# A change to a kernel

A Trainium2 kernel in Tile for eight cores. Each change is traced through the code before it is run; then its result is given, and at the end why.

## The inputs

From the reference program:

~~~python
D_MODEL = 1024
BATCH = 1
SEQ = 256
DEPTH = 2
GRID_W = 64
MLSTM_HEADS = 4
MLSTM_HD = 128
MLSTM_W = MLSTM_HEADS * MLSTM_HD
MLSTM_CHUNK = 64
CONV_W = 5
ATTN_HEADS = 8
KV_HEADS = 2
ATTN_HD = 64
ATTN_W = ATTN_HEADS * ATTN_HD
KV_W = KV_HEADS * ATTN_HD
Q_BLOCK = 128
ROPE_BASE = 10000.0
N_GROUPS = 4
EXPERTS_PER_GROUP = 8
N_EXPERTS = N_GROUPS * EXPERTS_PER_GROUP
TOP_K = 2
EXPERT_HIDDEN = 512
NORM_EPS = 1e-6
SPLIT_SIZES = (MLSTM_W, MLSTM_W, MLSTM_W, MLSTM_W, 4 * MLSTM_HEADS, ATTN_W, KV_W, KV_W, D_MODEL, D_MODEL)
IN_W = sum(SPLIT_SIZES)
kernel_name = 'hybrid_mlstm_gqa_hmoe_encoder'
~~~

The reference program's inputs, by name, type and shape, before any split over the cores:

~~~text
x: bfloat16 [1, 256, 1024]
c: bfloat16 [1, 1024]
w_ada: bfloat16 [2, 1024, 6144]
b_ada: bfloat16 [2, 6144]
norm1_g: bfloat16 [2, 1024]
w_in: bfloat16 [2, 1024, 4880]
b_in: bfloat16 [2, 4880]
conv_w: bfloat16 [2, 5, 1, 1024]
conv_b: bfloat16 [2, 1024]
mlstm_norm_g: bfloat16 [2, 512]
q_norm_g: bfloat16 [2, 64]
k_norm_g: bfloat16 [2, 64]
w_branch_m: bfloat16 [2, 512, 1024]
w_branch_a: bfloat16 [2, 512, 1024]
w_out: bfloat16 [2, 1024, 1024]
norm2_g: bfloat16 [2, 1024]
w_router_group: bfloat16 [2, 1024, 4]
b_router_group: bfloat16 [2, 4]
w_router_expert: bfloat16 [2, 1024, 32]
b_router_expert: bfloat16 [2, 32]
w_gate: bfloat16 [2, 32, 1024, 512]
w_up: bfloat16 [2, 32, 1024, 512]
w_down: bfloat16 [2, 32, 512, 1024]
final_norm_g: bfloat16 [1024]
~~~

## The kernel

This version passes the check below. Parts that the changes do not touch are left out, as marked.

~~~python
import numpy as np
import ml_dtypes
from concourse import mybir
import concourse.bass as bass
BF = mybir.dt.bfloat16
F32 = mybir.dt.float32
I32 = mybir.dt.int32
A = mybir.ActivationFunctionType
O = mybir.AluOpType
X = mybir.AxisListType.X
G8 = [list(range(8))]
AX = ("core_a", "core_b", "hbm")
# ... lines 13 to 23 stand in the diff
    return {
        "x": (None, None, AX),
        "norm1_g": (None, AX),
        "norm2_g": (None, AX),
        "final_norm_g": (AX,),
        "w_branch_m": (None, None, AX),
        "w_branch_a": (None, None, AX),
        "w_out": (None, None, AX),
# ... lines 32 to 46 left out
    S = np.concatenate([-np.sin(angr), np.sin(angr), -np.sin(angc), np.sin(angc)], 1)
# ... lines 48 to 65 left out
def kernel(tc, ins, outs):
    nc = tc.nc
    V, S, P, T = nc.vector, nc.scalar, nc.gpsimd, nc.tensor
    cf_n, cb_n, pf_n, mk_n = _tables()
    cf_d, cb_d, pf_d, mk_d = [nc.inline_tensor(a, name=n) for a, n in ((cf_n, "t_cf"), (cb_n, "t_cb"), (pf_n, "t_pf"), (mk_n, "t_mk"))]
    sp = nc.sync
    pid = sp.partition_id()
# ... lines 73 to 78 left out
    def mm(out, lhsT, rhs, start, stop):
        T.matmul(out, lhsT, rhs, start=start, stop=stop)
    with tc.sbuf_pool(name="sb", bufs=1) as sb, tc.sbuf_pool(name="wk", bufs=1) as wk, \
            tc.sbuf_pool(name="wm", bufs=12) as wmp, tc.psum_pool(name="ps", bufs=8) as psp:
        _n = [0]
        def ps(shape, dtype=F32):
            _n[0] += 1
            return psp.tile(shape, dtype, name="p%d" % _n[0], tag="bank")
        def pt(n, name, r=None):
            f = wt([128, n // 2] if r is None else [128, r, n // 2], F32, name)
            return f, f[:].bitcast(BF)
        def st(shape, dtype, name):
            return sb.tile(shape, dtype, name=name)
        def wt(shape, dtype, name):
            _n[0] += 1
            return wk.tile(shape, dtype, name="%s_%d" % (name, _n[0]), tag=TAG.get(name, name))
# ... lines 95 to 100 left out
        xt = wt([128, 2, 128], BF, "xt")
        rows = st([36, 128], BF, "rows")
        rowl = st([15, 128], BF, "rowl")
        rowb = st([1, 2, NA], BF, "rowb")
# ... lines 105 to 108 left out
        win, wbm, wba, wo, wmt = {}, {}, {}, {}, {}
        ad = S.dma_start
        gd_ = P.dma_start
        mhalf = st([128, 8], F32, "mhalf")
        V.memset(mhalf[:], -0.5)
# ... lines 114 to 120 stand in the diff
        ad(out=xt[:], in_=ins["x"][0].rearrange("(t p) f -> p t f", p=128))
        S.activation(th8[:], mhalf[:], A.Tanh)
        ad(out=rowa[2:3, :], in_=ins["norm1_g"][0:1, :])
        ad(out=rowa[0:2, :], in_=ins["b_ada"].rearrange("l (m d) -> m l d", m=6)[0:2, 0, bass.ds(apid * 128, 128)])
        for m in range(2):
            sp.dma_start(out=wada[:, :, m, :],
                         in_=ins["w_ada"][0, :, bass.ds(pid * 128 + m * 1024, 128)].rearrange("(k p) f -> p k f", p=128))
        sp.dma_start(out=cf[:, 0:256], in_=cf_d[:, 0:256])
        sp.dma_start(out=qkg[:, :, 0:64], in_=ins["q_norm_g"][:, :].unsqueeze(0))
        sp.dma_start(out=qkg[:, :, 64:128], in_=ins["k_norm_g"][:, :].unsqueeze(0))
        gh_, gk_ = gpid // 2, gpid // 4
        d = 0
        for off, n in ((2064 + gpid * 64, 64), (2576 + gk_ * 64, 64), (2704 + gk_ * 64, 64), (2048, 16), (1024 + gh_ * 128, 128)):
            gd_(out=rowb[:, :, d:d + n], in_=bin_[:, bass.ds(off, n)].unsqueeze(0))
            d += n
        for i, off in enumerate((gh_ * 128, 512 + gh_ * 128, 1536 + gh_ * 128, 2832 + gpid * 128, 3856 + gpid * 128)):
            gd_(out=rows[26 + 2 * i:28 + 2 * i, :], in_=bin_[:, bass.ds(off, 128)])
        def conv_loads():
            for i in range(2):
                gd_(out=rows[2 + 12 * i:12 + 12 * i, :], in_=ins["conv_w"][:, :, 0, bass.ds(gh_ * 128 + 512 * i, 128)].rearrange("l j d -> (l j) d"))
                gd_(out=rows[12 + 12 * i:14 + 12 * i, :], in_=ins["conv_b"][:, bass.ds(gh_ * 128 + 512 * i, 128)])
            gd_(out=rows[0:2, :], in_=ins["mlstm_norm_g"][:, bass.ds(gh_ * 128, 128)])
        def load_win(l, a, b):
            d = 0
            hp, kp = pid // 2, pid // 4
            for i, (off, n) in enumerate(((2064 + pid * 64, 64), (2576 + kp * 64, 64), (2704 + kp * 64, 64), (2048, 16),
                           (1024 + hp * 128, 128), (hp * 128, 128), (512 + hp * 128, 128), (1536 + hp * 128, 128),
                           (2832 + pid * 128, 128), (3856 + pid * 128, 128))):
                if a <= i < b:
                    sp.dma_start(out=win[l][:, :, d:d + n],
                                 in_=ins["w_in"][l, :, bass.ds(off, n)].rearrange("(k p) f -> p k f", p=128))
                d += n
        win[0] = wt([128, 8, NW], BF, "win")
        load_win(0, 0, 5)
        conv_loads()
        wad2 = wmp.tile([128, 8, 512], BF, name="wad2", tag="wm")
        wad1 = []
# ... lines 158 to 164 stand in the diff
                        sp.dma_start(out=ws[e][:].rearrange("p (k h) f -> p k h f", h=2)[:, k:k + 2, h, :],
                                     in_=ins["w_down"][l, e].rearrange("(k p) (h f) -> p k h f", p=128, h=2)[:, k:k + 2, h, :])
            for e in range(4):
                wmt[l, 2, e] = ws[e]
# ... lines 169 to 196 stand in the diff
            nm = ("w_gate", "w_up", "w_down")[kind]
# ... lines 198 to 204 stand in the diff
                    src = src.rearrange("(k p) (h f) -> p k h f", p=128, h=2)
                    for k in range(4):
                        sp.dma_start(out=w[:, 2 * k:2 * k + 2, :], in_=src[:, k])
                else:
                    src = src.rearrange("(k p) f -> p k f", p=128)
                    for a, b in ((0, 1), (1, 3), (3, 4), (4, 5), (5, 7), (7, 8)):
                        sp.dma_start(out=w[:, a:b, :], in_=src[:, a:b, :])
                wmt[l, kind, e] = w
# ... lines 213 to 220 left out
        S.activation(th8[:], c8[:, 0:8], A.Tanh, scale=0.5)
# ... lines 222 to 241 left out
        def mods(ws, out, bias):
            mods_ev(*mods_mm(ws), out, bias)
# ... lines 244 to 254 left out
        def allgather(pairs, mid=None):
            with tc.collective(replica_groups=G8, shared_outs=[o[:] for o, _, _ in pairs], sems=len(pairs)) as cc:
                incs = []
                for (o, i, pat), sm in zip(pairs, cc.sems):
                    incs.append(cc.remote_dma_broadcast_einops(o[:], i[:], remote_sem=sm, repeat=pat))
                if mid is not None:
                    mid()
                for (o, i, pat), sm, inc in zip(pairs, cc.sems, incs):
                    cc.wait_inc(sm, inc, acquire=[o[:]])
# ... lines 264 to 268 left out
        def warm(src, n, w=512):
            p = ps([128, 512])
            for i in range(n):
                mm(p[:, 0:w], identb, src[:, 0:w], True, True)
        def weave(chains, known={}):
            free, done, now, ask, live, need, last = {}, dict(known), {}, {}, 0, set(), {}
            for i, g in enumerate(chains):
                now[i], ask[i] = 0.0, next(g, None)
            while any(a is not None for a in ask.values()):
                best = None
                for i, a in ask.items():
                    if a is None:
                        continue
                    if a[0] in ("bank", "free", "set"):
                        best = (-1.0, i, 0.0)
                        break
                    if i in need and live >= 8:
                        continue
                    if any(n not in done for n in a[2:]):
                        continue
                    t = max([now[i] + (0.0 if last.get(i) == a[0] == "T" else LAT.get(last.get(i), 0.0)), free.get(a[0], 0.0)] + [done[n] for n in a[2:]])
                    if best is None or t < best[0] - 0.05:
                        best = (t, i, t)
                _, i, t = best
                a = ask[i]
                if a[0] == "set":
                    done[a[1]] = now[i] + LAT.get(last.get(i), 0.0)
                elif a[0] == "free":
                    live -= 1
                elif a[0] == "bank":
                    need.add(i)
                else:
                    if i in need:
                        need.discard(i)
                        live += 1
                    free[a[0]] = t + a[1]
                    now[i], last[i] = t + a[1], a[0]
                ask[i] = next(chains[i], None)
        colv = st([128, 51], F32, "colv")
        prep = {}
        mall = st([128, 2, 48], F32, "mall")
        sh1 = st([128, 8, 2], BF, "sh1")
        tsum = st([128, 2, 2], F32, "tsum")
        sel = st([36, 2, 10], BF, "sel")
# ... lines 313 to 337 left out
        def consts(l, shv, shc):
            w = win[l]
            pcb = ps([128, 512])
            for k in range(8):
                for h in range(2):
                    mm(pcb[:, 0:NA], shc(k, h).to_broadcast([128, 128]), w[:, k, 0:NA], k == 0 and h == 0, False)
            mm(pcb[:, 0:NA], onesb[0:1, :], rowb[0:1, l, :], False, True)
            return pcb
        def consts_ev(pcb):
            cbc = wt([128, NA], F32, "cbc")
            S.copy(cbc[:], pcb[:, 0:NA])
            return cbc
        def tap_sums():
# ... lines 351 to 373 stand in the diff
            s2 = wt([128, 8, 2], BF, "s2")
            V.tensor_copy(s2[:, :, 0], sh2)
            V.tensor_tensor(s2[:, :, 1], sh2, s2[:, :, 0], O.subtract)
# ... lines 377 to 383 left out
        def pick(l, lo_, hi_):
# ... lines 385 to 388 left out
            V.tensor_reduce(modt[:, l, lo_:hi_], tmp[:], X, O.add)
        def send_x(l, xs, mid=None):
            n = 518 if l == 0 else 516
            pay_, pay = pt(n, "pay0")
# ... lines 393 to 395 left out
            S.activation(sq[:], xs[:], A.Square)
# ... lines 397 to 403 left out
            ev_, ev = pt(n, "ev0", 8)
            allgather([(ev_, pay_, "R p f -> S p R f")], mid and (lambda: mid(pay)))
            dln = wt([128, 1], F32, "dln")
            S.activation(dln[:], pay[:, 0:1], A.Softplus)
            return ev, pay
        def layer(l, xs, ev, pre):
            w = win[l]
            tap = lambda i, j: colv[:, 17 + 12 * i + 5 * l + j:18 + 12 * i + 5 * l + j]
            def projT(j):
                p = ps([128, 256])
                for k in range(8):
                    for h in range(2):
                        mm(p[:], w[:, k, NA + 128 * j:NA + 128 * j + 128], ev[:, k, h * 256:(h + 1) * 256],
# ... lines 417 to 426 stand in the diff
            def c_g(j):
                yield "bank",
                p = ps([128, 256])
                yield from col_steps(p[:], j, lambda k, h: ev[:, k, h * 256:(h + 1) * 256], 256, 4, "qh", "vm", "tho")
                tmp = wt([128, 256], F32, "tg%d" % j)
# ... lines 432 to 438 stand in the diff
            def c_mods():
                yield "bank",
                yield "T", .85, "ct", "xa"
# ... lines 442 to 444 left out
                V.tensor_copy(colv[:, 0:15], pm[:, 256:271])
                mods_ev(pm, n, paym[:, 256:264].bitcast(F32), colv[:, 0:4])
                yield "free",
            def c_rstd():
                ss = wt([128, 2], F32, "ss")
                yield "V", .09
                V.tensor_reduce(ss[:], ev[:, :, 512:516].bitcast(F32).rearrange("p r t -> p t r"), X, O.add)
# ... lines 452 to 457 left out
                st_["rstd"] = rstd
                yield "set", "rstd"
# ... lines 460 to 464 left out
                rbs = wt([128, 256], F32, "rbs")
# ... lines 466 to 485 left out
            def c_tok():
# ... lines 487 to 489 left out
                if l == 0:
# ... lines 491 to 496 left out
                    yield "free",
                else:
                    st_["cbc"] = pre[0]
                    yield "set", "cc"
                yield "set", "cbc"
                for t in range(2):
                    yield "V", .35, "rstd"
                    V.scalar_tensor_tensor(xa[:, t, 0:208], pa[:, t, :], st_["rstd"][:, t:t + 1], st_["cbc"][:, 0:208], O.mult, O.add)
                yield "free",
                yield "set", "xa"
            def c_const():
                if l == 0:
                    yield "bank",
                    yield "T", .2, "cc"
                    pcv = ps([128, 512])
                    mm(pcv[:, 15:51], rows[:], identb[0:36, 0:36], True, True)
                    yield "V", .12, "xa"
                    V.tensor_copy(colv[:, 15:51], pcv[:, 15:51])
                    yield "free",
                    yield "V", .3
                    tap_sums()
# ... lines 518 to 531 stand in the diff
                yield "S", .1, "xa"
                S.activation(sp_[:].unsqueeze(3), gx[:, :, :, 1, bass.ds(ahp, 1)], A.Softplus, scale=-1.0)
                st_["sp"] = sp_
                yield "set", "sp0"
                gi = wt([128, 2, 2], F32, "gi")
                yield "S", .1
                S.copy(gi[:].unsqueeze(3), gx[:, :, :, 0, bass.ds(ahp, 1)])
                yield "bank",
                yield "T", .95
# ... lines 541 to 549 left out
                yield "bank",
                yield "T", 1.2
# ... lines 552 to 595 left out
                V.tensor_tensor(kp[:, 2:258], p[:], st_["rbs"][:], O.mult)
# ... lines 597 to 613 left out
            def c_q():
# ... lines 615 to 619 left out
                V.tensor_tensor(qp[:, bass.ds(4 - vhalf * 4, 132)], p[:], st_["rbs"][:, bass.ds(vhalf * 124, 132)], O.mult)
# ... lines 621 to 631 left out
                S.activation(th[:], acc[:], A.Tanh, scale=0.5)
                yield "V", .2
                V.scalar_tensor_tensor(acc[:], th[:], 1.0, acc[:], O.add, O.mult)
                st_["qh"] = acc
                yield "set", "qh"
            def c_v():
                yield "bank",
                pv_ = ps([128, 2, NA - 208])
                yield from tok_steps(pv_, 208, NA, "xa", "ct")
                for t in range(2):
                    yield "V", .26
                    V.scalar_tensor_tensor(xa[:, t, 208:NA], pv_[:, t, :], st_["rstd"][:, t:t + 1], st_["cbc"][:, 208:NA], O.mult, O.add)
                yield "free",
                yield "set", "vm"
            def c_o():
                yield "bank",
                pmo = ps([128, 128])
                yield from col_steps(pmo[:], 2, lambda k, h: ev[:, k, bass.ds(thalf * 128 + h * 256, 128)], 128, 2, "xa", "ct")
                mo = wt([128, 128], F32, "mo")
                yield "V", .2, "rbs"
# ... lines 652 to 658 stand in the diff
            def c_attn():
                xq = xa[:, :, 0:128]
                sqa = wt([128, 2, 128], F32, "sqa")
                yield "S", .31, "xa"
                S.activation(sqa[:], xq, A.Square)
                ssq = wt([128, 4], F32, "ssq")
                yield "V", .34
                V.tensor_reduce(ssq[:], sqa[:].rearrange("p t (a f) -> p (t a) f", f=64), X, O.add)
# ... lines 667 to 671 left out
                st_["rq"] = rq
                yield "set", "rq"
            def c_prep():
                if l == 0:
                    yield "bank",
                    yield "T", .2
# ... lines 678 to 684 left out
            def c_rope():
# ... lines 686 to 689 left out
                rb = wt([128, 2, 128], F32, "rb")
# ... lines 691 to 696 left out
                ra = wt([128, 2, 128], F32, "ra")
# ... lines 698 to 701 left out
                ro = wt([128, 2, 2, 64], F32, "ro")
# ... lines 703 to 770 left out
            def c_mix():
# ... lines 772 to 789 left out
                At = wt([128, 256], F32, "At")
# ... lines 791 to 820 left out
                yield "free",
# ... lines 822 to 824 left out
                yield "free",
# ... lines 826 to 828 left out
                yield "V", .2, "tho"
                V.scalar_tensor_tensor(hs[:], st_["tho"][:], 1.0, hs[:], O.add, O.mult)
                yield "bank",
                yield "T", .3
# ... lines 833 to 837 left out
                yield "free",
                yield "S", .2
                S.copy(paym[:, 0:128], hn[:])
# ... lines 841 to 846 stand in the diff
                evy = wt([128, 4 * (256 + 264)], F32, "evy")
                eva_ = evy[:, 0:1024].rearrange("p (r f) -> p r f", r=8)
                evm_ = evy[:, 1024:1024 + 4 * ne].rearrange("p (r f) -> p r f", r=8)
                eva, evm = eva_.bitcast(BF), evm_.bitcast(BF)
# ... lines 851 to 857 stand in the diff
                    mm(pa_[:], wba[l][:, r, :], eva[:, r, :], r == 0, r == 7)
                mg = wt([128, 256], F32, "mg")
                V.scalar_tensor_tensor(mg[:], sg[4][:], 1.0, pa_[:], O.add, O.mult)
                pm_ = ps([128, 2, 128])
                for r in range(4):
                    for h in range(2):
                        mm(pm_[:], wbm[l][:, r, :], evm[:, 2 * r:2 * r + 2, h * 128:(h + 1) * 128],
                           r == 0 and h == 0, r == 3 and h == 1)
                mg2 = wt([128, 256], F32, "mg2")
                V.scalar_tensor_tensor(mg2[:], sg[3][:], 1.0, pm_[:].rearrange("p a b -> p (a b)"), O.add, O.mult)
                V.tensor_tensor(mg[:], mg[:], mg2[:], O.add)
                n2 = 512
                pay2_, pay2 = pt(n2, "pay2")
# ... lines 871 to 877 stand in the diff
                    pick(0, 2, 6)
                    V.scalar_tensor_tensor(G[:, 0, 1:2], modt[:, 0, 4:5], 1.0, colv[:, 12:13], O.add, O.mult)
                crb = router_consts(l)
                gh = wt([128, 1], F32, "gh")
                V.tensor_scalar(gh[:], modt[:, l, 2:3], 0.5, None, O.mult)
                warm(pay2, 16 if l == 0 else 20, 256)
                po = ps([128, 256])
# ... lines 885 to 893 stand in the diff
                V.tensor_scalar(u2[:], xm[:], G[:, l, 1:2], None, O.mult)
                sq = wt([128, 256], F32, "sq")
                S.activation(sq[:], xm[:], A.Square)
# ... lines 897 to 926 stand in the diff
                rsqrt(rs2[:], ms2[:], 2)
                ri2 = wt([128, 2], F32, "ri2")
                V.tensor_tensor(ri2[:], ms2[:], rs2[:], O.mult)
                lg = wt([128, 2, 36], F32, "lg")
                for t in range(2):
                    V.scalar_tensor_tensor(lg[:, t, :], ls[:, t, 0:36], rs2[:, t:t + 1], crb[:], O.mult, O.add)
                gm = wt([128, 2], F32, "gm")
                V.tensor_reduce(gm[:], lg[:, :, 0:4], X, O.max)
# ... lines 935 to 939 left out
                S.activation(ge[:], gd[:], A.Exp)
# ... lines 941 to 962 left out
                cw = wt([128, 2, 4], F32, "cw")
# ... lines 964 to 977 left out
                def count():
# ... lines 979 to 982 left out
                    V.tensor_reduce(cmx[:], pcn[:], X, O.max)
# ... lines 984 to 987 left out
                    V.tensor_reduce(no[:], ov[:], X, O.add)
# ... lines 989 to 993 left out
                ED = F32 if l == 0 else BF
                rsrc = wt([128, 8, 256], ED, "rsrc")
                moeb = wt([128, 2, 2048], BF, "moeb")
                xg = moeb[:, 0].rearrange("p (h k f) -> p h k f", h=2, k=8)
                rw = moeb[:, 1].rearrange("p (h f) -> p h f", h=2)
                te = lambda a: a.rearrange("p t e -> p (t e)").unsqueeze(2).to_broadcast([128, 8, 32])
                flat = lambda a: a.rearrange("p t (e j) -> p (t e) j", j=32)
                evw_ = wt([128, 8, 6], F32, "evw")
                nis = []
                def expert_pass(first):
                    ohb = wt([128, 2, 128], BF, "ohb")
                    V.tensor_tensor(flat(ohb[:]), iota.unsqueeze(1).to_broadcast([128, 8, 32]), te(pos[:]), O.is_equal)
                    ohri = wt([128, 2, 128], F32, "ohri")
                    V.tensor_tensor(ohri[:], ohb[:], ri2[:].unsqueeze(2).to_broadcast([128, 2, 128]), O.mult)
                    if first:
                        nis.append(count())
# ... lines 1010 to 1018 stand in the diff
                    for t in range(2):
                        mm(prr[:], onesf, ohri[:, t, :], t == 0, t == 1)
                    rrow = wt([128, 128], F32, "rrow")
                    S.copy(rrow[:], prr[:])
# ... lines 1023 to 1025 left out
                    for t in range(2):
                        mm(pw[:, 1:2], ohri[:, t, :], onesf[:, 0:1], t == 0, t == 1)
                    xps = {}
                    for k in range(0, 8, 2):
                        if nh == 1:
                            for k_ in (k, k + 1):
                                V.scalar_tensor_tensor(xg[:, 0, k_, :], rrow[:], sh2[:, k_:k_ + 1], pxg[k_ // 4][:, k_ % 4, :], O.mult, O.add)
# ... lines 1033 to 1035 left out
                        for k_ in (k, k + 1):
                            V.scalar_tensor_tensor(xp[:, k_ % 4, :], rrow[:], sh2[:, k_:k_ + 1], pxg[k_ // 4][:, k_ % 4, :], O.mult, O.add)
                        S.copy(xg[:, 0, k:k + 2, :], xp[:, k % 4:k % 4 + 2, :])
# ... lines 1039 to 1048 left out
                    for kind, pp_ in ((0, pg_), (1, pu_)):
                        for k in range(8):
                            for h in range(nh):
                                for e in range(4):
                                    T.matmul(pp_[32 * e:32 * e + 32, :], xg[:, h, k, 32 * e:32 * e + 32], wmt[l, kind, e][:, k, :],
                                             start=(k == 0 and h == 0), stop=(k == 7 and h == nh - 1), tile_position=(0, 32 * e))
                    if first:
                        weights()
                    ohw = wt([128, 2, 128], F32, "ohw")
# ... lines 1058 to 1065 stand in the diff
                    poT = ps([128, 2, 128], BF)
                    for t in range(2):
                        T.transpose(poT[:, t, :], ohb[:, t, :], identb)
                    for t in range(2):
                        mm(pw[:, 0:1], ohw[:, t, :], onesf[:, 0:1], t == 0, t == 1)
# ... lines 1071 to 1073 left out
                    for hf in range(2):
                        V.tensor_tensor(tha[:, hf * 256:hf * 256 + 256], tha[:, hf * 256:hf * 256 + 256], pu_[:, hf * 256:hf * 256 + 256], O.mult)
                        pat.append(ps([128, 2, 128]))
                        for f in range(2):
                            T.transpose(pat[hf][:, f, :], tha[:, (2 * hf + f) * 128:(2 * hf + f + 1) * 128], identf)
                        S.copy(at[:, 0, 2 * hf:2 * hf + 2], pat[hf][:])
                    if nh == 2:
                        for hf in range(2):
                            V.tensor_tensor(at[:, 1, 2 * hf:2 * hf + 2], pat[hf][:], at[:, 0, 2 * hf:2 * hf + 2], O.subtract)
# ... lines 1083 to 1092 stand in the diff
                            k = q * 2 + kk
                            for h in range(nh):
                                mm(pcb_[:, kk, :], rw[:, h, k * 128:(k + 1) * 128], ohT[:], h == 0, h == nh - 1)
                        if not first:
                            V.tensor_tensor(rsrc[:, 2 * q:2 * q + 2, :], rsrc[:, 2 * q:2 * q + 2, :], pcb_[:], O.add)
                        elif q == 3:
                            V.tensor_copy(rsrc[:, 7, :], pcb_[:, 1])
                            S.copy(rsrc[:, 6, :], pcb_[:, 0])
                        elif q % 2 == 0:
                            S.copy(rsrc[:, 2 * q:2 * q + 2, :], pcb_[:])
                        else:
                            V.tensor_copy(rsrc[:, 2 * q:2 * q + 2, :], pcb_[:])
                    for q in range(4):
                        pd = ps([128, 256])
                        for f in range(4):
                            for h in range(nh):
                                for e in range(4):
                                    T.matmul(pd[32 * e:32 * e + 32, :], at[:, h, f, 32 * e:32 * e + 32],
                                             wmt[l, 2, e][:, 2 * f + q // 2, (q % 2) * 256:(q % 2) * 256 + 256],
                                             start=(f == 0 and h == 0), stop=(f == 3 and h == nh - 1), tile_position=(0, 32 * e))
                        S.activation(rw[:, 0, q * 256:(q + 1) * 256], pd[:], A.Identity, scale=wrow[:])
                        if nh == 2:
                            V.scalar_tensor_tensor(rw[:, 1, q * 256:(q + 1) * 256], pd[:], wrow[:], rw[:, 0, q * 256:(q + 1) * 256],
                                                   O.mult, O.subtract)
                        if q > 0:
                            combine(q - 1)
                    combine(3)
                expert_pass(True)
                ni = nis[0]
                nreg = nc.values_load(ni[0:1, 0:1], min_val=0, max_val=8)
                with tc.For_i(0, nreg):
                    V.tensor_scalar(pos[:], pos[:], -32.0, None, O.add)
# ... lines 1125 to 1135 stand in the diff
                pick(1, 0, 6)
                for i in range(2):
                    V.scalar_tensor_tensor(G[:, 1, i:i + 1], modt[:, 1, 3 * i + 1:3 * i + 2], 1.0, colv[:, 11 + 2 * i:12 + 2 * i], O.add, O.mult)
                V.tensor_copy(sh1[:, :, 0], mall[:, 1, 0:8])
                V.tensor_tensor(sh1[:, :, 1], mall[:, 1, 0:8], sh1[:, :, 0], O.subtract)
                nxt = consts(1, None, lambda k, h: sh1[:, k, h:h + 1])
            if l == 1:
                return (rdst, hv, modt[:, l, 5:6], xm), None
            y = wt([128, 256], F32, "y")
            for h in hv:
                V.tensor_reduce(y[:, h], rdst[:, :, h].rearrange("p r f -> p f r"), X, O.add)
# ... lines 1147 to 1149 left out
        def late_loads():
            gd_(out=rowl[0:4, :], in_=ins["b_ada"][0, bass.ds(2048 + gpid * 512, 512)].rearrange("(m d) -> m d", d=128))
            gd_(out=rowl[4:10, :], in_=ins["b_ada"][1, bass.ds(gpid * 768, 768)].rearrange("(m d) -> m d", d=128))
            gd_(out=rowl[10:12, :], in_=ins["norm1_g"][:, :])
            gd_(out=rowl[12:14, :], in_=ins["norm2_g"][:, :])
            gd_(out=rowl[14:15, :], in_=ins["final_norm_g"][:].unsqueeze(0))
            sp.dma_start(out=br[:, :, 0:4], in_=ins["b_router_group"][:, :].unsqueeze(0))
            sp.dma_start(out=br[:, :, 4:36], in_=ins["b_router_expert"][:, :].unsqueeze(0))
            for l in range(2):
                sp.dma_start(out=wr[:, l, :, 0:4], in_=ins["w_router_group"][l].rearrange("(k p) f -> p k f", p=128))
                sp.dma_start(out=wr[:, l, :, 4:36], in_=ins["w_router_expert"][l].rearrange("(k p) f -> p k f", p=128))
            sp.dma_start(out=wrs[:, :, 0:4], in_=ins["w_router_group"][:, bass.ds(pid * 128, 128), :].rearrange("l p f -> p l f"))
            sp.dma_start(out=wrs[:, :, 4:36], in_=ins["w_router_expert"][:, bass.ds(pid * 128, 128), :].rearrange("l p f -> p l f"))
        def after_send(pay):
            gate(win[0][0:1, 0, NA:NA + 1], pay[0:1, 256:257])
            load_win(0, 5, 7)
            sp.dma_start(out=cf[:, 256:], in_=cf_d[:, 256:])
            sp.dma_start(out=mk[:], in_=mk_d[bass.ds(pid, 1), :, :].rearrange("a p f -> (a p) f"))
            sp.dma_start(out=pf[:], in_=pf_d[bass.ds(pid, 1), :, :].rearrange("a p f -> (a p) f"))
            load_win(0, 7, 10)
            load_ada0()
            load_proj(0)
            late_loads()
            warm(pay, 9)
            warm(pay, 4, 256)
        ev, pay = send_x(0, xs, after_send)
        first.__exit__(None, None, None)
# ... lines 1177 to 1183 stand in the diff
        payf_, payf = pt(264, "payf", None)
        evf_ = wt([128, 2, 8, 66], F32, "evf")
        evf = evf_[:].bitcast(BF)
# ... lines 1187 to 1189 left out
        ob = wt([128, 2, 8, 128], BF, "ob")
        with tc.manual_schedule(engines=ORD):
            for t, h in enumerate(hv):
                V.tensor_reduce(y[:, h], rdst[:, :, h].rearrange("p r f -> p f r"), X, O.add)
                V.scalar_tensor_tensor(xn[:, h], y[:, h], g2, xm[:, h], O.mult, O.add)
                S.activation(sq[:, h], xn[:, h], A.Square)
                V.tensor_scalar(xf[:, h], xn[:, h], colv[:, 14:15], None, O.mult)
                mm(pq[:, t:t + 1], sq[:, h], onesf[:, 0:1], True, True)
                T.transpose(pf_t[:, t, :], xf[:, h], identf)
                S.copy(payf[:, t * 132 + 128:t * 132 + 130].bitcast(F32), pq[:, t:t + 1])
                S.copy(payf[:, t * 132:t * 132 + 128], pf_t[:, t])
            sl = [slice(t * 66, t * 66 + 65) for t in range(2)]
            with tc.collective(replica_groups=G8, shared_outs=[evf_[:, t, :, 0:65] for t in range(2)], sems=2) as cc:
                incs = [cc.remote_dma_broadcast_einops(evf_[:, t, :, 0:65], payf_[:, sl[t]], remote_sem=cc.sems[t], repeat="R p f -> S p R f")
                        for t in range(2)]
                for t in range(2):
                    cc.wait_inc(cc.sems[t], incs[t], acquire=[evf_[:, t, :, 0:65]])
# ... lines 1207 to 1215 left out
~~~

## The check

Each version is built for the chip and then run in the instruction-level simulator with its race detector on. The run must end, and the outputs must be finite and agree with the reference within bounds. A version can fail by a data race, a semaphore race, a deadlock, NaN or inf, wrong values, a read of memory that it has not written, or a refusal by the build. The simulator fills memory that was never written with NaN and refuses most reads of bytes that still belong to an earlier tile. Tile gives a tile its slot at its first write; tiles of one tag take their slots in the order in which the code first writes them, while other ready work may be reordered; a deadlock over slots is found when the kernel is built.

## Change 1, to the kernel above

~~~diff
--- before.py
+++ after.py
@@ -13,11 +13,11 @@
 EPS = 1e-6
 CT = .00045
 LAT = {"T": .21, "V": .13, "S": .13, "P": .1}
-ORD = {mybir.EngineType.PE, mybir.EngineType.DVE, mybir.EngineType.Activation, mybir.EngineType.Pool}
+ORD = {mybir.EngineType.PE, mybir.EngineType.DVE, mybir.EngineType.Activation, mybir.EngineType.Pool, mybir.EngineType.SP}
 NA = 336
 NW = NA + 640
 TAG = {a: g.split()[0] for g in (
-    "ev0 ev3 rdst", "evy rsrc ob wad1b", "ev2 evf moeb", "pay0 pay3 payf", "dg th1 uh xt", "sqa ro oh mg2", "ra At ohw", "rb vm ohri",
+    "ev0 ev3 rdst", "evy rsrc ob", "ev2 evf moeb", "pay0 pay3 payf", "dg th1 uh xt", "sqa ro oh mg2", "ra At ohw", "rb vm ohri",
     "paya pay2", "acc1 tg4", "AT u", "mo mg sq", "du PT", "W tha", "Pm at",
     "acc0 ohb", "th0 ohT", "hl0 rrow", "xs0 xs2", "xp0 qkp") for a in g.split()}
 def input_shard_spec():
@@ -114,7 +114,7 @@
         th8 = st([128, 8], F32, "th8")
         wada = wt([128, 8, 2, 128], BF, "wada")
         bin_ = ins["b_in"]
-        first = tc.manual_schedule(engines=ORD | {mybir.EngineType.SP})
+        first = tc.manual_schedule(engines=ORD)
         first.__enter__()
         ad(out=cb[:], in_=cb_d[:, :])
         ad(out=crow[:], in_=ins["c"].rearrange("o (k p) -> (o k) p", p=128))
@@ -158,7 +158,7 @@
         def load_down(l, after):
             ws = [wmp.tile([128, 8, 512], BF, name="wm_%d_2_%d" % (l, e), tag="wm") for e in range(4)]
             if after is not None:
-                gate(ws[0][0:1, 0, 0:1], after)
+                gate(ws[0][0:1, :, 0], after)
             for h in range(2):
                 for e in range(4):
                     for k in range(0, 4, 2):
@@ -169,28 +169,23 @@
         def load_ada0():
             for k in range(0, 8, 2):
                 sp.dma_start(out=wad2[:, k:k + 2, :], in_=ins["w_ada"][0, k * 128:k * 128 + 256, bass.ds(2048 + pid * 512, 512)].rearrange("(k p) f -> p k f", p=128))
-        def load_ada1(part, after=None):
-            if part == 0:
-                wad1.append(wk.tile([128, 8, 256], BF, name="wad1a", tag="wada"))
-            else:
-                wad1.append(wt([128, 8, 512], BF, "wad1b"))
-            if after is not None:
-                gate(wad1[part][0:1, 0, 0:1], after)
-            off, n = ((0, 256), (256, 512))[part]
-            for k in range(0, 8, 2):
-                sp.dma_start(out=wad1[part][:, k:k + 2, :], in_=ins["w_ada"][1, k * 128:k * 128 + 256, bass.ds(pid * 768 + off, n)]
-                             .rearrange("(k p) f -> p k f", p=128))
+        def load_ada1():
+            for part, tag in enumerate(("wada", "wad1", "wp")):
+                t = wk.tile([128, 8, 256], BF, name="wad1%d" % part, tag=tag)
+                for k in range(0, 8, 2):
+                    sp.dma_start(out=t[:, k:k + 2, :], in_=ins["w_ada"][1, k * 128:k * 128 + 256, bass.ds(pid * 768 + 256 * part, 256)]
+                                 .rearrange("(k p) f -> p k f", p=128))
+                wad1.append((t, 2))
         def load_proj(l, after=None):
-            wbm[l] = wt([128, 4, 128], BF, "wbm")
-            wba[l] = wt([128, 8, 128], BF, "wba")
-            wo[l] = wt([128, 8, 128], BF, "wo")
+            wp = wt([128, 20, 128], BF, "wp")
+            wbm[l], wba[l], wo[l] = wp[:, 0:4], wp[:, 4:12], wp[:, 12:20]
             if after is not None:
                 for t_ in (wbm, wba, wo):
-                    gate(t_[l][0:1, 0, 0:1], after)
+                    gate(t_[l][:, 0, 0:8], after)
             for h in range(2):
                 sp.dma_start(out=wba[l][64 * h:64 * h + 64], in_=ins["w_branch_a"][l].rearrange("(k p) f -> p k f", p=64))
-            sp.dma_start(out=wbm[l][:], in_=ins["w_branch_m"][l].rearrange("(k p) f -> p k f", p=128))
-            sp.dma_start(out=wo[l][:], in_=ins["w_out"][l].rearrange("(k p) f -> p k f", p=128))
+            sp.dma_start(out=wbm[l], in_=ins["w_branch_m"][l].rearrange("(k p) f -> p k f", p=128))
+            sp.dma_start(out=wo[l], in_=ins["w_out"][l].rearrange("(k p) f -> p k f", p=128))
         def gate(tile_ap, after):
             V.tensor_copy(tile_ap, after)
         def load_moe(l, kind, es, after=None):
@@ -198,7 +193,7 @@
             for e in es:
                 w = wmp.tile([128, 8, 512], BF, name="wm_%d_%d_%d" % (l, kind, e), tag="wm")
                 if after is not None:
-                    gate(w[0:1, 0, 0:1], after)
+                    gate(w[0:1, :, 0], after)
                     after = None
                 src = ins[nm][l, e]
                 if kind == 2:
@@ -351,23 +346,27 @@
             for l in range(2):
                 for i in range(2):
                     V.tensor_reduce(tsum[:, l, i:i + 1], colv[:, 17 + 12 * i + 5 * l:22 + 12 * i + 5 * l], X, O.add)
-        def consts2(l, shv):
+        def consts2(l, shv, j0, j1):
             w = win[l]
             pst = ps([128, 512])
-            mm(pst[:, 0:10], rows[:], sel[:, l], True, False)
+            mm(pst[:, 2 * j0:2 * j1], rows[:], sel[:, l, 2 * j0:2 * j1], True, False)
             for k in range(8):
-                for j in range(5):
-                    mm(pst[:, 2 * j:2 * j + 2], w[:, k, NA + 128 * j:NA + 128 * j + 128], shv(k), False, k == 7 and j == 4)
+                for j in range(j0, j1):
+                    mm(pst[:, 2 * j:2 * j + 2], w[:, k, NA + 128 * j:NA + 128 * j + 128], shv(k), False, k == 7 and j == j1 - 1)
             return pst
-        def consts2_ev(l, pst):
-            ct = wt([128, 5], F32, "ct")
-            V.tensor_reduce(ct[:], pst[:, 0:10].rearrange("p (n two) -> p n two", two=2), X, O.add)
+        def consts2_ev(l, pst, j0, j1):
+            ct = wt([128, 5], F32, "ct%d" % j0)
+            V.tensor_reduce(ct[:, j0:j1], pst[:, 2 * j0:2 * j1].rearrange("p (n two) -> p n two", two=2), X, O.add)
+            return ct
+        def conv_bias(l, ct):
             cvb = wt([128, 2], F32, "cvb")
             for i in range(2):
                 S.activation(cvb[:, i:i + 1], ct[:, i:i + 1], A.Identity, scale=tsum[:, l, i:i + 1], bias=colv[:, 27 + 12 * i + l:28 + 12 * i + l])
+            return cvb
+        def half_const(ct):
             cth = wt([128, 5], F32, "cth")
-            S.activation(cth[:], ct[:], A.Copy, scale=0.5)
-            return ct, cth, cvb
+            S.activation(cth[:, 2:5], ct[:, 2:5], A.Copy, scale=0.5)
+            return cth
         def router_consts(l):
             pr = ps([128, 36])
             sh2 = mall[:, l, 24:32]
@@ -417,10 +416,6 @@
                            k == 0 and h == 0, k == 7 and h == 1)
                 return p
             st_ = {}
-            load_moe(l, 0, range(4), after=ev[0:1, 0, 0:1])
-            if l == 1:
-                load_moe(l, 1, range(1))
-                load_proj(1, ev[0:1, 0, 0:1])
             xa = wt([128, 2, NA], F32, "xa")
             paym_, paym = pt(264, "paym")
             sg = {}
@@ -432,7 +427,7 @@
                 yield "V", .34, "rbs"
                 V.tensor_tensor(tmp[:], p[:], st_["rbs"][:], O.mult)
                 yield "free",
-                yield "S", .4, "sp"
+                yield "S", .4, "sp", "cth"
                 S.activation(tmp[:], tmp[:], A.Tanh, scale=0.5, bias=st_["cth"][:, j:j + 1])
                 sg[j] = tmp
                 yield "set", "g%d" % j
@@ -518,14 +513,25 @@
                 if l == 0:
                     yield "bank",
                     yield "T", 1.25, "cc"
-                    pst = consts2(0, lambda k: ev[:, k, 516:518])
+                    pst = consts2(0, lambda k: ev[:, k, 516:518], 0, 5)
                     yield "V", .07
-                    st_["ct"], st_["cth"], st_["cvb"] = consts2_ev(0, pst)
-                    yield "S", .66
+                    st_["ct"] = ct = consts2_ev(0, pst, 0, 5)
                     yield "free",
+                    yield "S", .56
+                    st_["cvb"] = conv_bias(0, ct)
+                    yield "set", "ct"
                 else:
-                    st_["ct"], st_["cth"], st_["cvb"] = pre[1]
-                yield "set", "ct"
+                    st_["ct"], st_["cvb"] = pre[1:]
+                    yield "set", "ct"
+                    yield "bank",
+                    yield "T", .75, "xa"
+                    pst = consts2(1, lambda k: sh1[:, k, :], 2, 5)
+                    yield "V", .07
+                    ct = consts2_ev(1, pst, 2, 5)
+                    yield "free",
+                yield "S", .1
+                st_["cth"] = half_const(ct)
+                yield "set", "cth"
             def c_decay():
                 gx = xa[:, :, 192:208].rearrange("p t (d two h) -> p t d two h", d=2, two=2)
                 sp_ = wt([128, 2, 2], F32, "sp_")
@@ -652,7 +658,7 @@
                 V.tensor_tensor(mo[:], pmo[:], st_["rbs"][:, bass.ds(vhalf * 128, 128)], O.mult)
                 yield "free",
                 tho = wt([128, 128], F32, "tho")
-                yield "S", .29, "sp"
+                yield "S", .29, "sp", "cth"
                 S.activation(tho[:], mo[:], A.Tanh, scale=0.5, bias=st_["cth"][:, 2:3])
                 st_["tho"] = tho
                 yield "set", "tho"
@@ -841,6 +847,12 @@
                 yield "V", .2
                 V.tensor_tensor(paym[:, 128:256], hn[:], paym[:, 0:128], O.subtract)
             with tc.manual_schedule(engines=ORD):
+                if l == 0:
+                    load_moe(0, 0, range(3), after=ev[0:1, 0, 0:8])
+                else:
+                    load_win(1, 7, 10)
+                    load_proj(1, ev[:, 0, 0:8])
+                    load_moe(1, 0, range(4), after=ev[0:1, 0, 0:8])
                 weave([c_rstd(), c_prep(), c_mix(), c_decay(), c_tok(), c_table(), c_const(), c_k(), c_q(), c_attn(), c_rope(), c_v(), c_o(), c_va()] + ([c_mods()] if l == 0 else []) + [c_g(4)])
                 paya_ = st_["paya"]
                 ne = 264 if l == 0 else 256
@@ -851,7 +863,7 @@
                 allgather([(eva_, paya_, "R p f -> S p R f"), (evm_, paym_[:, 0:ne // 2], "R p f -> S p R f")])
                 if l == 0:
                     prepare(1)
-                weave([c_g(3)], {"qh": 0, "vm": 0, "tho": 0, "rbs": 0, "sp": 0})
+                weave([c_g(3)], {"qh": 0, "vm": 0, "tho": 0, "rbs": 0, "sp": 0, "cth": 0})
                 warm(w[:, 0], 4, 256)
                 pa_ = ps([128, 256])
                 for r in range(8):
@@ -871,7 +883,10 @@
                 split(pay2[:, 0:256], pay2[:, 256:512], mg[:])
                 ev2_, ev2 = pt(n2, "ev2", 8)
                 allgather([(ev2_, pay2_, "R p f -> S p R f")])
-                load_moe(l, 1, range(1) if l == 0 else (1, 2), after=evm[0:1, 0, 0:1])
+                if l == 0:
+                    load_moe(0, 0, (3,), after=evm[0:1, 0, 0:8])
+                else:
+                    load_moe(1, 1, (0,), after=evm[0:1, 0, 0:8])
                 warm(pay2, 12, 256)
                 if l == 0:
                     V.tensor_copy(mall[:, 0, 16:48].rearrange("p (r f) -> p r f", r=8), evm[:, :, 256:264].bitcast(F32))
@@ -885,9 +900,7 @@
                 for k in range(8):
                     for h in range(2):
                         mm(po[:], wo[l][:, k, :], ev2[:, k, h * 256:(h + 1) * 256], k == 0 and h == 0, k == 7 and h == 1)
-                if l == 0:
-                    load_ada1(0, ev2[0:1, 0, 0:1])
-                    load_ada1(1, ev2[0:1, 0, 0:1])
+                load_moe(l, 1, (0, 1) if l == 0 else (1, 2), after=ev2[0:1, 0, 0:8])
                 xm = wt([128, 256], F32, "xm")
                 V.scalar_tensor_tensor(xm[:], po[:], gh[:], xs[:], O.mult, O.add)
                 u2 = wt([128, 256], F32, "u")
@@ -897,30 +910,30 @@
                 uh = wt([128, 2, 256], BF, "uh")
                 split(uh[:, 0], uh[:, 1], u2[:])
                 plg = ps([128, 2, 37])
-                pt3 = ps([128, 2, 2, 128], BF)
+                n3 = 2 - l
+                pt3 = ps([128, 2, n3, 128], BF)
                 for t in range(2):
                     mm(plg[:, t, 36:37], sq[:, t * 128:(t + 1) * 128], onesf[:, 0:1], True, True)
-                for h in range(2):
+                for h in range(n3):
                     for t in range(2):
                         T.transpose(pt3[:, t, h, :], uh[:, h, t * 128:(t + 1) * 128], identb)
                 for t in range(2):
                     for h in range(2):
                         mm(plg[:, t, 0:36], uh[:, h, t * 128:(t + 1) * 128], wrs[:, l, :], h == 0, h == 1)
-                pay3_, pay3 = pt(660, "pay3")
-                V.tensor_copy(pay3[:, 0:512], pt3[:].rearrange("p t h f -> p (t h f)"))
-                S.copy(pay3[:, 512:660].bitcast(F32), plg[:].rearrange("p t f -> p (t f)"))
-                ev3_, ev3 = pt(660, "ev3", 8)
+                b3 = 256 * n3
+                pay3_, pay3 = pt(b3 + 148, "pay3")
+                V.tensor_copy(pay3[:, 0:b3], pt3[:].rearrange("p t h f -> p (t h f)"))
+                S.copy(pay3[:, b3:].bitcast(F32), plg[:].rearrange("p t f -> p (t f)"))
+                ev3_, ev3 = pt(b3 + 148, "ev3", 8)
                 allgather([(ev3_, pay3_, "R p f -> S p R f")])
-            warm(ev3[:, 0], 9)
-            if l == 1:
-                load_moe(1, 1, (3,), after=ev3[0:1, 0, 0:1])
-                load_down(1, ev3[0:1, 0, 0:1])
-            if l == 0:
-                load_moe(0, 1, (1, 2, 3), after=ev3[0:1, 0, 0:1])
-                load_down(0, None)
+            warm(ev3[:, 0], 9, min(512, b3 + 148))
             with tc.manual_schedule(engines=ORD):
+                load_moe(l, 1, (2, 3) if l == 0 else (3,), after=ev3[0:1, 0, 0:8])
+                load_down(l, ev3[0:1, 0, 0:8])
+                if l == 0:
+                    load_ada1()
                 ls = wt([128, 2, 37], F32, "ls")
-                V.tensor_reduce(ls[:].rearrange("p t f -> p (t f)"), ev3[:, :, 512:660].bitcast(F32).rearrange("p r f -> p f r"), X, O.add)
+                V.tensor_reduce(ls[:].rearrange("p t f -> p (t f)"), ev3[:, :, b3:].bitcast(F32).rearrange("p r f -> p f r"), X, O.add)
                 ms2 = wt([128, 2], F32, "ms2")
                 V.tensor_scalar(ms2[:], ls[:, :, 36], 1.0 / 1024, EPS, O.mult, O.add)
                 rs2 = wt([128, 2], F32, "rs2")
@@ -1010,9 +1023,9 @@
                     pxg = [ps([128, 4, 128]) for _ in range(2)]
                     def gather(k):
                         for t in range(2):
-                            for h in range(2):
-                                mm(pxg[k // 4][:, k % 4, :], ev3[:, k, t * 256 + h * 128:t * 256 + h * 128 + 128], ohb[:, t, :],
-                                   t == 0 and h == 0, t == 1 and h == 1)
+                            for h in range(n3):
+                                mm(pxg[k // 4][:, k % 4, :], ev3[:, k, (t * n3 + h) * 128:(t * n3 + h) * 128 + 128], ohb[:, t, :],
+                                   t == 0 and h == 0, t == 1 and h == n3 - 1)
                     for k in range(4):
                         gather(k)
                     prr = ps([128, 128])
@@ -1058,8 +1071,8 @@
                     V.tensor_tensor(flat(ohw[:]), flat(ohb[:]), te(cw[:]), O.mult)
                     if first and l == 0:
                         win[1] = wt([128, 8, NW], BF, "win")
-                        gate(win[1][0:1, 0, 0:1], cw[0:1, 0, 0:1])
-                        load_win(1, 0, 10)
+                        gate(win[1][0:1, 0, 0:320:64], cw[0:1].rearrange("p t e -> p (t e)")[:, 0:5])
+                        load_win(1, 0, 5)
                     tha = wt([128, 512], F32, "tha")
                     S.activation(tha[:], pg_[:], A.Tanh, scale=rr[:])
                     V.scalar_tensor_tensor(tha[:], tha[:], 1.0, pg_[:], O.add, O.mult)
@@ -1083,10 +1096,6 @@
                     wrow = wt([128, 1], F32, "wrow")
                     V.tensor_copy(wrow[:], pw[:, 0:1])
                     S.copy(ohT[:], poT[:].rearrange("p t f -> p (t f)"))
-                    if first and l == 0:
-                        paym2_ = wt([128, 6], F32, "paym2")
-                        mods([(wad1[0], 2), (wad1[1], 4)], paym2_[:], colv[:, 4:10])
-                        allgather([(evw_, paym2_, "R p f -> S p R f")])
                     def combine(q):
                         pcb_ = ps([128, 2, 256])
                         for kk in range(2):
@@ -1125,11 +1134,21 @@
                     expert_pass(False)
             rdst = wt([128, 8, 256], ED, "rdst")
             hv = [slice(0, 128), slice(128, 256)]
-            with tc.collective(replica_groups=G8, shared_outs=[rdst[:, :, h] for h in hv], sems=2) as cc:
+            if l == 0:
+                paym2_ = wt([128, 6], F32, "paym2")
+                mods(wad1, paym2_[:], colv[:, 4:10])
+            with tc.collective(replica_groups=G8, shared_outs=[rdst[:, :, h] for h in hv] + [evw_[:]] * (1 - l), sems=3 - l) as cc:
                 incs = [cc.remote_dma_broadcast_einops(rdst[:, :, h], rsrc[:, :, h], remote_sem=sm, rearrange="R p S f -> S p R f")
                         for h, sm in zip(hv, cc.sems)]
+                if l == 0:
+                    incw = cc.remote_dma_broadcast_einops(evw_[:], paym2_[:], remote_sem=cc.sems[2], repeat="R p f -> S p R f")
                 for h, sm, inc in zip(hv, cc.sems, incs):
                     cc.wait_inc(sm, inc, acquire=[rdst[:, :, h]])
+                if l == 0:
+                    cc.wait_inc(cc.sems[2], incw, acquire=[evw_[:]])
+            if l == 0:
+                gate(win[1][0:1, 0, NA:NW:128], rdst[0:1, 0, 0:5])
+                load_win(1, 5, 7)
             nxt = None
             if l == 0:
                 V.tensor_copy(mall[:, 1, :].rearrange("p (r f) -> p r f", r=8), evw_[:])
@@ -1177,7 +1196,8 @@
         xs, pre = layer(0, xs, ev, None)
         with tc.manual_schedule(engines=ORD):
             ev, pay = send_x(1, xs)
-            pre = (consts_ev(pre), consts2_ev(1, consts2(1, lambda k: sh1[:, k, :])))
+            ct = consts2_ev(1, consts2(1, lambda k: sh1[:, k, :], 0, 2), 0, 2)
+            pre = (consts_ev(pre), ct, conv_bias(1, ct))
             warm(pay, 12, 256)
         xs, _ = layer(1, xs, ev, pre)
         rdst, hv, g2, xm = xs
~~~

### Trace

1. Hunks in order.
 (a) `ORD` gains SP; TAG drops `wad1b` from the evy group.
 (b) `first` uses plain `ORD`, the same five engines as before.
 (c) Gates in `load_down` and `load_moe` widen from one element to `[0:1, :, 0]`.
 (d) `load_ada1` makes three [128,8,256] tiles on tags wada, wad1, wp; `load_proj` makes one `wp` tile [128,20,128] with three slices.
 (e) `consts2` takes j0,j1; `consts2_ev` splits into `conv_bias` and `half_const`; tags `ct0`, `ct2`.
 (f) Weight loads move in `layer`; `c_const` and `c_g`/`c_o` use a new name `cth`.
 (g) `n3 = 2 - l` halves pt3, pay3 and ev3 in layer 1.
 (h) win[1] loads in three parts.
 (i) The evw exchange joins the rdst collective with `sems=3 - l`.
 (j) The caller builds `pre` as (cbc, ct, cvb).

2. Are the widened gates legal, and do they cover every DMA? `gate(w[0:1, :, 0], after)` writes [1,8] bf16 with a step of 512 elements; `ev[0:1, 0, 0:8]` is [1,8]. Both lie in SBUF at partition 0. The DMAs write `w[:, a:b, :]` for (0,1),(1,3),(3,4),(4,5),(5,7),(7,8); each contains at least one gated k, so each has a write-after-write edge to the gate. In `load_down` the view `(k h)` runs over the same eight rows of ws[0]. Tiles without a gate of their own need none for correctness: their first write waits on their slot.

3. `load_proj`: `gate(t_[l][:, 0, 0:8], after)` with after=`ev[:, 0, 0:8]` is [128,8] on both sides. Slices 0:4, 4:12, 12:20 sum to 20, and wbm reads r<4, wba r<8, wo k<8. The two 64-partition loads of wba both meet the 128-partition gate. Since `wbm[l]` is now an access pattern, `out=wbm[l]` is correct and `wbm[l][:, r, :]` still indexes it.

4. Can the slots of `wm` (12) deadlock? Layer 0 first writes: wad2 (in `load_ada0`), gate 0,1,2 (`range(3)`), gate 3, up 0,1, up 2,3, down 0..3. That is 13. Number 12 is down 2; number 13, down 3, needs wad2's slot. wad2 was loaded for the modulation work of layer 0, which `weave` completes through `c_mods` (body partly left out) before ev3 exists. Layer 1 writes 4 gates, up 0, up 1,2, up 3, down 4 = 12, each onto a tile read by layer 0's expert passes, which precede them in the code. No load in SP's fixed order waits for something issued behind it on SP. No cycle appears.

5. Tags wada, wad1, wp, one buffer each. Order on wp: wp of layer 0 (after_send), wad1 part 2 (`load_ada1`, after ev3), wp of layer 1. The second waits for the `mm(po[:], wo[l]...` reads, already issued on PE; the third waits for `mods(wad1, ...)`, in the code before layer 1. The part tile holds 8·256·2 = 4096 B within 5120 B. wada holds 4096 B both times. The old evy group now passes from evy straight to rsrc, whose first write waits for the evm readers. Closed by the call order.

6. Space: wp equals the old 1024+2048+2048 = 5120 B. The evy group keeps 8320 B. Tag wad1 adds 4096 B and ct2 a small tile. The constant tables are not fully printed, so no total can be formed; growth is small.

7. Does `mods` still get what it expects? Before: `[(wad1[0], 2), (wad1[1], 4)]`; now three `(t, 2)`, in order of columns 0, 256, 512 of the 768, giving six outputs for `paym2_` [128,6] and `colv[:, 4:10]`. The body of `mods_mm` is left out; the pair form is unchanged.

8. win[1] by columns. The pieces start at 0,64,128,192,208,336,464,592,720,848. First gate `0:320:64` gives 0,64,128,192,256: one in each of the first five pieces (256 lies in 208:336). The source is five of cw's eight values, [1,5]. The second gate `NA:NW:128` gives 336,464,592,720,848, five against `rdst[0:1, 0, 0:5]`, after `wait_inc` acquires that half. Then (5,7) fills 336:592, and (7,10) in layer 1 fills 592:976. Does anything read columns sooner? `consts(1, ...)` reads 0:336; `consts2(1, ..., 0, 2)` reads 336:592; j=2..4 are read only in layer 1's `c_const`, `c_o`, `c_g`, whose weave stands after `load_win(1, 7, 10)`. All 976 columns are loaded, so no gate residue survives.

9. The split of `consts2`. For (2,5): `mm(pst[:, 4:10], rows, sel[:, 1, 4:10], True, False)` starts the bank; then 8·3 matmuls onto 4:6, 6:8, 8:10 with start False add, and stop falls at k=7, j=4. The Trainium skill's PSUM page says a first matmul clears the bits over the bank and later ones add where the bit is set; columns 4:10 are all set by the first. The reduction reads 4:10 only, into ct[:, 2:5]. For (0,2) the same holds with 0:4.

10. Unwritten reads of ct? In layer 1 `st_["ct"]` has columns 0:2 only. `conv_bias` reads i = 0,1; `half_const` is given the other tile and reads 2:5, writing `cth[:, 2:5]`. Readers of cth: `c_o` column 2, `c_g` columns 3 and 4. `c_k` and `c_q` have left-out lines; their projections are 0 and 1. `pre[1:]` unpacks to two names. sh1 is written by V at the end of layer 0 and is not rewritten in printed code.

11. The generators. In layer 1 `c_const` sets "ct" first, asks a bank, then waits for "xa". A bank counts as live only when the T step is taken (`need.discard(i); live += 1`), so waiting on xa holds none; after it, V has no named wait and "free" follows. "cth" is set in both branches, before nothing that it depends on. The second weave is given `"cth": 0`. In layer 0 "free" now precedes the conv bias, which reads SBUF ct, not pst. Closed.

12. Layer 1's single half. b3=256; pay3 has 404 bf16 = 202 fp32; `pay3[:, 256:]` is 148 bf16 = 74 fp32 = 2·37. Row pitch 808 B divides by 4, so the fp32 view is aligned. Gather at l=1 reads t·128, for t=0 and 1: 0:128, 128:256; start and stop fall at t=0 and t=1. At l=0 `(2t+h)*128` equals the old index. warm takes min(512, 404)=404 columns. Does accuracy suffer? Only the expert inputs lose the low half, on top of a bf16 path; the logits in `plg` still use both halves of uh, so routing keeps its precision.

13. The joined collective. At l=0 there are three shared outs and three sems; `zip(hv, cc.sems)` uses 0 and 1, evw uses `cc.sems[2]`, with its own inc and wait. At l=1 two of each. `V.tensor_copy(mall[:, 1, :]...evw_)` follows the acquire. paym2_ is written by `mods` before the broadcast. No semaphore is shared.

14. Weighing. Nothing printed fails. SP order within the layer is free of a forward wait; the `For_i` stands under a schedule with SP now, and SP has no load in the loop since loads occur only under `first`. The riskiest new access is layer 1's read of win columns 592:976 in `c_const`, closed by `load_win(1, 7, 10)` ahead of the weave. Remaining doubt lies in the space total and in the left-out readers of `st_["ct"]`. The forecast is a pass.

Verdict before the run: it passes the check (chance of passing: 79 in 100).

### Result

The version produced NaN or inf.

~~~text
concourse.bass_interp.WorkerFailure: Worker process crashed during simulation: 1 (exit code 1), 2 (exit code 1), 3 (exit code 1), 4 (exit code 1), 5 (exit code 1), 6 (exit code 1), 7 (exit code 1), 8 (exit code 1)
Worker 1 raised bass_rust.NonfiniteError: ev3_326_2612 has 40 nan elements, 0.07735148514851485%
(The other workers' errors are in this exception's `raised`, and on stderr.)
~~~

## Trying a fix

The message finds 40 NaN in `ev3_326_2612`, 0.07735 percent, so the read covers 51712 = 128 · 404 elements. That is layer 1's `warm(ev3[:, 0], 9, min(512, b3 + 148))`: with b3 = 256 it streams columns 0:404 as bf16. Columns 256:404 hold 74 fp32 words per partition, written through `pay3[:, b3:].bitcast(F32)`. The low half of an fp32 word is arbitrary bits, and about one pattern in 256 has an all-ones exponent; 74 · 128 / 256 = 37 agrees with 40. Layer 0's width stays 512 = b3, before its fp32 tail. The new width in the change set this off. The repair must keep `warm` inside true bf16 columns, which end at b3 in both layers. The other printed `warm` calls with visible packing stop before fp32 columns.

~~~diff
--- before.py
+++ after.py
@@ -927,5 +927,5 @@
                 ev3_, ev3 = pt(b3 + 148, "ev3", 8)
                 allgather([(ev3_, pay3_, "R p f -> S p R f")])
-            warm(ev3[:, 0], 9, min(512, b3 + 148))
+            warm(ev3[:, 0], 9, b3)
             with tc.manual_schedule(engines=ORD):
                 load_moe(l, 1, (2, 3) if l == 0 else (3,), after=ev3[0:1, 0, 0:8])
~~~

`warm` now reads 512 columns in layer 0, as before, and 256 in layer 1, all written by the bf16 copy of `pt3`. The fp32 tail is read only through its fp32 view. No slot, byte or semaphore count changes. What remains is code the stop hid: layer 1's experts on one half of `u2`, the late weight loads, the final sums and their accuracy. None of these shows a printed fault, so a pass is expected. Chance of passing: 90 in 100.

The patched version passed the check.

The pass confirms that the width set off the NaN, and that no fault in the later code fails this check; the patched version was not run on a chip. It cures the fault, since the mistyped operand read is gone rather than excused, and adds no order. The results never used that product, so the patch changes no output. It gives up 148 warm-up columns in each of layer 1's nine products, and no other printed place needs mending.

## Why change 1 failed

The rule that decides the case is that a matmul takes its operand at the dtype of its view, and a bf16 view over fp32 words gives bit patterns that are not values. That an operand is checked for finite values comes from the message; that the operand is a matmul's, and the dtype mix, come from the code. Before the change the default `w=512` stopped exactly where the fp32 part began, at 512 of 660.

On a chip the values would be dropped with that bank, and only the checker objects.

The trace in hindsight. Step 12 went wrong. It computed "warm takes min(512, 404)=404 columns" and treated this as a bounds question, though it had just counted `pay3[:, 256:]` as 74 fp32. Setting that boundary, 256, beside the width 404 would have shown the overlap. In layer 0 the two are both 512, so only layer 1 meets it.

Step 14's "Nothing printed fails" inherits that miss, and its riskiest access, columns 592:976 of win, was not the one that failed. The slot count of step 4 and the column arithmetic of steps 8 and 9 hold on recount. Step 1(g) says that `pay3` and `ev3` are halved; only their bf16 part is, and the 148 columns of fp32 data stay, so the rows go from 660 to 404 columns. The trace named no second fault, and the run of the patched version showed none.

To carry over. When a packed payload changes its layout, compare the columns of every read, dummy and warm-up reads included, with the column where the dtype changes, not only with the buffer's end. fp32 bits taken as bf16 operands can be NaN even when the product is discarded.
